# A change to a kernel

A Trainium2 kernel in raw Bass. Each change is traced through the code before it is run; then its result is given, and at the end why.

## The inputs

From the reference program:

~~~python
D_MODEL = 1024
BATCH = 1
SEQ = 512
DEPTH = 2
GRID_W = 64
CTX_LEN = 256
BLK = 128
ROPE_BASE = 10000.0
NORM_EPS = 1e-6
A_HEADS = 8
A_KV_HEADS = 2
A_HD = 64
A_WINDOW = 128
B_HEADS = 4
B_HD = 128
B_CHUNK = 128
B_FORGET_BIAS = 3.0
C_HEADS = 4
C_Q_LORA = 512
C_KV_LORA = 256
C_NOPE = 128
C_ROPE = 64
C_VD = 128
D_HEADS = 4
D_HD = 64
D_VD = 2 * D_HD
N_BRANCH = 4
BRANCH_W = 512
FFN_HIDDEN = ((8 * D_MODEL + 3 * 256 - 1) // (3 * 256)) * 256
IN_SPLITS = (A_HEADS * A_HD, A_KV_HEADS * A_HD, A_KV_HEADS * A_HD,
             B_HEADS * B_HD, B_HEADS * B_HD, B_HEADS * B_HD, 4 * B_HEADS, B_HEADS * B_HD,
             C_Q_LORA, C_KV_LORA, C_ROPE,
             D_HEADS * 2 * D_HD, D_HEADS * 2 * D_HD, D_HEADS * D_VD,
             N_BRANCH * D_MODEL)
IN_OFFSETS = tuple(int(o) for o in np.cumsum(IN_SPLITS)[:-1])
D_IN = sum(IN_SPLITS)
kernel_name = 'hybrid_gated_parallel_mixer_dit'
_drawn_inputs = setup_inputs
def setup_inputs(seed: int = 0) -> dict:
    key = jax.random.key(seed)
    ks = iter(jax.random.split(key, 32))
    f32 = jnp.float32
    def nrm(shape, scale):
        return jax.random.normal(next(ks), shape, f32) * scale
    def gain(shape):
        return 1.0 + nrm(shape, 0.05)
    L = DEPTH
    forget_offset = jnp.repeat(jnp.array([0.0, B_FORGET_BIAS, 0.0, B_FORGET_BIAS], f32), B_HEADS)
    return {
        'x': nrm((BATCH, SEQ, D_MODEL), 1.0),
        'c': nrm((BATCH, D_MODEL), 1.0),
        'ctx': nrm((BATCH, CTX_LEN, D_MODEL), 1.0),
        'c_ctx': nrm((D_MODEL,), 1.0),
        'w_mod': nrm((L, D_MODEL, 6 * D_MODEL), 0.5 * D_MODEL ** -0.5),
        'b_mod': nrm((L, 6 * D_MODEL), 0.01),
        'g_mix_pre': gain((L, D_MODEL)),
        'g_mix_post': gain((L, D_MODEL)),
        'g_ffn_pre': gain((L, D_MODEL)),
        'g_ffn_post': gain((L, D_MODEL)),
        'w_in': nrm((L, D_MODEL, D_IN), D_MODEL ** -0.5),
        'a_sink': nrm((L, A_HEADS), 1.0),
        'b_gate_bias': nrm((L, 4 * B_HEADS), 0.1) + forget_offset,
        'c_g_q': gain((L, C_Q_LORA)),
        'c_g_kv': gain((L, C_KV_LORA)),
        'c_w_uq': nrm((L, C_Q_LORA, C_HEADS * (C_NOPE + C_ROPE)), C_Q_LORA ** -0.5),
        'c_w_uk': nrm((L, C_KV_LORA, C_HEADS * C_NOPE), C_KV_LORA ** -0.5),
        'c_w_uv': nrm((L, C_KV_LORA, C_HEADS * C_VD), C_KV_LORA ** -0.5),
        'd_lam_q1': nrm((L, D_HD), 0.1),
        'd_lam_k1': nrm((L, D_HD), 0.1),
        'd_lam_q2': nrm((L, D_HD), 0.1),
        'd_lam_k2': nrm((L, D_HD), 0.1),
        'd_g_sub': gain((L, D_VD)),
        'w_branch': nrm((L, N_BRANCH, BRANCH_W, D_MODEL), BRANCH_W ** -0.5),
        'w_out': nrm((L, D_MODEL, D_MODEL), D_MODEL ** -0.5),
        'w_gate_up': nrm((L, D_MODEL, 2 * FFN_HIDDEN), D_MODEL ** -0.5),
        'w_down': nrm((L, FFN_HIDDEN, D_MODEL), FFN_HIDDEN ** -0.5),
    }
def setup_inputs(seed=0):
    import zlib
    import numpy as np
    out = dict(_drawn_inputs(seed))
    spreads = {}
    factors = {'a_sink': 200.0,
     'c_g_q': 8.0,
     'c_g_kv': 8.0,
     'd_lam_q1': 5.803,
     'd_lam_k1': 200.0,
     'd_lam_q2': 30.207,
     'd_g_sub': 16.793}
    for name, (base, spread) in spreads.items():
        noise = np.random.default_rng([zlib.crc32(name.encode()), seed]).standard_normal(out[name].shape)
        drawn = base * np.exp(spread * noise) if base else spread * noise
        out[name] = jnp.asarray(drawn.astype(out[name].dtype))
    for name, factor in factors.items():
        out[name] = (out[name] * factor).astype(out[name].dtype)
    return out
~~~

## The kernel

This version passes the check below. Parts that the changes do not touch are left out, as marked.

~~~python
from contextlib import ExitStack
from itertools import chain
import numpy as np
import concourse.bass as bass
from concourse import mybir
ALU = mybir.AluOpType
ACT = mybir.ActivationFunctionType
AX = mybir.AxisListType.X
F32 = mybir.dt.float32
F32R = mybir.dt.float32r
BF16 = mybir.dt.bfloat16
P = 128
D_MODEL, SEQ, CTX_LEN, DEPTH, GRID_W, ROPE_BASE = 1024, 512, 256, 2, 64, 10000.0
TOK = CTX_LEN + SEQ
NT = TOK // P
CT = CTX_LEN // P
KD = D_MODEL // P
# ... lines 18 to 20 left out
HD = 128
C_NOPE, C_ROPE = 128, 64
# ... lines 23 to 25 left out
BW = 512
# ... lines 27 to 39 left out
UNIT = 2048
WT = TOK
# ... lines 42 to 45 left out
    def __init__(self, layer, name, n, nt, kc, lat, x, kind, dst=None):
        self.layer, self.name, self.n, self.nt, self.kc, self.lat = layer, name, n, nt, kc, lat
        self.x, self.kind, self.dst = x, kind, dst
        self.last = self.early = False
        self.halves = 1 if lat else 2
def groups_of(phase):
    kind, _, arg = phase
# ... lines 53 to 59 stand in the diff
    def behind(self, at):
        return [i for i in range(self.per * at, self.per * (at + 1)) if i < self.end - self.first]
    def rest(self, weight_units):
        return range(min(self.per * weight_units, self.end - self.first), self.end - self.first)
def plan():
    phases = [("setup", 0, None), ("load_x", 0, None), ("mod", 0, None)]
# ... lines 66 to 103 left out
    unit = tile = hid = merged = 0
    last = None
# ... lines 106 to 113 left out
    last.last = True
    for before, (kind, _, groups) in zip(phases, phases[1:]):
        if before[0] in ("norm_mix", "norm_ffn", "split_merged"):
# ... lines 117 to 119 left out
    for at, name, l, first, end, tile in ((0, "misc", 0, 8, 15, 4), (0, "d_q", 0, 15, 21, 20), (0, "w_out", 0, 21, 24, 24),
                                          (0, "up0", 1, 0, 11, 0), (1, "misc", 1, 11, 18, 4), (1, "d_q", 1, 18, 24, 20)):
# ... lines 122 to 126 left out
    first = whole if g.name in SQUARED else 1 if peel or g.early else 0
    end = whole - (1 if g.last and g.n % 2 == 0 else 0)
# ... lines 129 to 136 left out
        end = 0
# ... lines 138 to 149 left out
    return sum(fill_quota(l, kind, j) for j in range(i + 1)) // (3 * KD)
# ... lines 151 to 166 left out
def build(nc, x, c, ctx_in, c_ctx, w_mod, b_mod, g_mix_pre, g_mix_post, g_ffn_pre, g_ffn_post, w_in, a_sink,
          b_gate_bias, c_g_q, c_g_kv, c_w_uq, c_w_uk, c_w_uv, d_lam_q1, d_lam_k1, d_lam_q2, d_lam_k2, d_g_sub,
          w_branch, w_out, w_gate_up, w_down, rope_cos, rope_sin, out):
    phases, n_units, background = plan()
    stack = ExitStack()
    with stack:
        def sb(name, shape, dt=F32):
            return stack.enter_context(nc.sbuf_tensor(name, shape, dt))
        def sem(name):
            return stack.enter_context(nc.semaphore(name))
        ident, ones = sb("ident", [P, P]), sb("ones", [P, P])
# ... lines 178 to 182 left out
        silu_c = sb("silu_c", [P, KD, 2])
# ... lines 184 to 189 left out
        lam_s = sb("lam_s", [P, DEPTH, 2])
# ... lines 191 to 194 left out
        mean, root = sb("mean", [P, NT]), sb("root", [P, NT])
# ... lines 196 to 207 left out
        u_base = nc.sbuf_base - 2 * KD * WT * 4
        w_raw = [sb(f"w_raw{i}", [P, UNIT]) for i in range(2)]
        w_hi = [sb(f"w_hi{i}", [P, UNIT], F32R) for i in range(2)]
        w_lo = [sb(f"w_lo{i}", [P, UNIT], F32R) for i in range(2)]
        NX = 33
        space = sb("space", [P, NX, WT])
# ... lines 214 to 225 left out
        mod_ring = [words(0, 3 * UNIT)[:, i * UNIT:(i + 1) * UNIT] for i in range(3)] + \
            [words(16, 5 * UNIT)[:, i * UNIT:(i + 1) * UNIT] for i in range(5)]
        first_part = nc.alloc_sbuf_tensor_at("first_part", [P, 8, 2, 256], F32, offset=u_base)
        def back_raw(bk, slot):
            return words(bk.tile, 2 * UNIT)[:, slot * UNIT:(slot + 1) * UNIT]
        def back_part(bk, slot):
# ... lines 232 to 237 stand in the diff
        c_st = words(29, 2 * HEADS * (HD + 1)).rearrange("p (d h n) -> p d h n", d=2, h=HEADS)
        B_TWO = words(8, 6 * BW).rearrange("p (r s h n) -> p r s h n", r=3, s=2, h=HEADS)
# ... lines 240 to 253 left out
        ps = stack.enter_context(nc.psum_tensor("ps", [P, 8, 512], F32))
# ... lines 255 to 259 left out
        vectors_in, scalars_in, bcast_in = sem("vectors_in"), sem("scalars_in"), sem("bcast_in")
        mod_landed = [sem(f"mod_landed{i}") for i in range(8)]
# ... lines 262 to 267 stand in the diff
        acc_free = [sem("acc_free0"), sem("acc_free1")]
        gate_silu, hid_ready, hid_hi_done, hid_split = (sem("gate_silu"), sem("hid_ready"), sem("hid_hi_done"),
# ... lines 270 to 273 left out
        square_done, square_used, sums_ready = sem("square_done"), sem("square_used"), sem("sums_ready")
        mean_ready, root_ready, diag_ready, rstd_ready = (sem("mean_ready"), sem("root_ready"), sem("diag_ready"),
                                                          sem("rstd_ready"))
        scaled, shifted, split_hi, split_lo = sem("scaled"), sem("shifted"), sem("split_hi"), sem("split_lo")
        h_loaded, h_stored, x_loaded = sem("h_loaded"), sem("h_stored"), [sem(f"x_loaded{t}") for t in range(NT)]
# ... lines 279 to 298 left out
        lf_abs, lf_log, lf_ready, cum_ready = sem("lf_abs"), sem("lf_log"), sem("lf_ready"), sem("cum_ready")
# ... lines 300 to 302 left out
            def did(self, ins):
                ins.then_inc(self.sem, 1)
                self.n += 1
            def wait(self):
                self.eng.wait_ge(self.sem, self.n)
        class Phases:
            def __init__(self, eng):
                self.eng, self.n = eng, 0
            def end(self):
# ... lines 312 to 320 left out
        def toks(lat):
            return LAT if lat else ALL
# ... lines 323 to 344 left out
        def norm_spec(kind, l):
            q = l == DEPTH - 1
            if kind == "norm_mix":
                return [(list(range(8, 16)), KD, False, lambda k, s: gain[:, l, 0, k, s:s + 1],
                         lambda k, s: mod_t[:, l, k, s:s + 1], (u_hi, u_lo), FFN_SCR)]
            if kind == "norm_ffn":
                return [(list(range(0, 8)), KD, q, lambda k, s: gain[:, l, 2, k, s:s + 1],
                         lambda k, s: mod_t[:, l, 24 + k, s:s + 1], (u_hi, u_lo), (16, 17, 18, 19, 20))]
            if kind == "norm_c":
                return [([12, 13], 2, False, lambda k, s: vec[:, l, ROWS["c_g_kv"] + k:ROWS["c_g_kv"] + k + 1],
                         None, (ckv_hi, ckv_lo), (14, 15, 24, 25, 26)),
                        (list(range(8, 12)), 4, q, lambda k, s: vec[:, l, ROWS["c_g_q"] + k:ROWS["c_g_q"] + k + 1],
                         None, (cq_hi, cq_lo), (14, 15, 24, 25, 26))]
            if kind == "post_mix":
                return [(list(range(8, 16)), KD, q, lambda k, s: gain[:, l, 1, k, s:s + 1], None, 0, (16, 17, 18, 19, 20))]
            return [(list(range(0, 8)), KD, q, lambda k, s: gain[:, l, 3, k, s:s + 1], None, 8, FFN_SCR)]
        def squared_before(kind, l):
            return kind != "norm_c"
# ... lines 363 to 443 left out
        def _(sp):
# ... lines 445 to 455 left out
            def load_unit(g, it, s):
# ... lines 457 to 490 left out
                elif name.startswith("uq"):
                    width, first = (C_NOPE, 0) if name == "uq_nope" else (C_ROPE, C_NOPE)
# ... lines 493 to 511 left out
                elif name == "w_out":
                    quarters(r8, w_out[l].rearrange("(k p) n -> p k n", p=P)[:, :, cols(0, 256, 256)])
                else:
                    first = COL["gates"] + D_MODEL * int(name[5]) if name.startswith("gates") else COL[name]
# ... lines 516 to 529 stand in the diff
            def flush():
                while rest:
                    load_back(*rest.pop(0))
            for index, phase in enumerate(phases):
                groups = groups_of(phase)
                bk = background.get(index)
                for g in groups:
                    def unit(it, s):
                        if g is not groups_in_order[0]:
                            load_unit(g, it, s)
                        if bk is not None and isinstance(it, int) and g.u0 - groups[0].u0 + s + 2 * it == 1:
                            sp.wait_ge(others_end, 3 * index)
                            sp.wait_ge(pe_end, index)
# ... lines 543 to 553 left out
                if bk is not None:
                    rest += [(bk, 0, i) for i in bk.rest(sum(g.n for g in groups))]
            sp.wait_ge(out_stored, 16 * (SEQ // P))
# ... lines 557 to 571 stand in the diff
                pe.wait_ge(back_summed, bk.b0 + i + 1 + 2 * bk.per * it)
                for j in range(2):
                    last = part_product(back_part(bk, (bk.b0 + i) % 2), j, 4 * (bk.first + i) + 8 * bk.per * it)
# ... lines 575 to 586 left out
            def early_unit(g):
                pe.wait_ge(w_lo_done, g.u0 + 1)
# ... lines 589 to 596 left out
            def gemm_unit(g, it, s, bk, at):
                slot = (g.u0 + s) % 2
                early = g.early and isinstance(it, int) and 2 * it + s == 0
                if not early:
                    pe.wait_ge(w_lo_done, g.u0 + s + 2 * it + 1)
# ... lines 602 to 613 left out
            def gemm(groups, bk):
                for g in groups:
# ... lines 616 to 619 left out
                        n.ysp += 1
                    pairs(pe, g, lambda it, s: gemm_unit(g, it, s, bk, g.u0 - groups[0].u0), peel=bk is not None)
# ... lines 622 to 643 stand in the diff
                        pe.wait_ge(tr_copied, n.tr - 1)
                    for i, tile in enumerate(src):
# ... lines 646 to 649 left out
            def fill_products(g, fill_bank):
                x_hi, x_lo = X[g.x]
                for v in range(g.n):
                    slot = (g.u0 + v) % 2
                    wv = [w[:, 0:g.kc * g.nt * P].rearrange("p (k n) -> p k n", k=g.kc)
                          for w in (w_hi[slot], w_lo[slot])]
                    pe.wait_ge(w_lo_done, g.u0 + v + 1)
                    for j in range(g.nt):
                        for half in range(g.halves):
# ... lines 659 to 661 left out
                            cols = fill_cols(g, half)
# ... lines 663 to 856 left out
            for index, (kind, l, arg) in enumerate(phases):
                if kind == "gemm":
                    gemm(arg, background.get(index))
                elif kind == "mod":
                    pe.wait_ge(vectors_in, 16 * 10 * DEPTH)
                    for ll in range(DEPTH):
                        nc.tensor.transpose(ps[:, ll, 0:N_ROWS], vec_rows[0:N_ROWS, ll, :],
# ... lines 864 to 878 stand in the diff
                        for half in range(2):
                            i = n.tr
                            if i >= 2:
                                pe.wait_ge(tr_copied, i - 1)
                            for b in range(4):
                                k = 4 * half + b
                                last = nc.tensor.transpose(ps[:, 4 + i % 2, b * P:(b + 1) * P],
                                                           x_tok[:, t, k * P:(k + 1) * P], ident[:, :])
# ... lines 887 to 894 stand in the diff
                        n.hi += sum(spec[1] for spec in norm_spec(kind, l))
                elif kind == "split_merged":
                    early_unit(phases[index + 1][2][0])
                elif kind.startswith("prep_"):
                    if kind != "prep_b":
                        transposes(v_blocks(kind, l))
                    else:
# ... lines 902 to 909 left out
                        nc.tensor.transpose(ps[0:48, 2, 0:P], r_in[:, :].rearrange("p d t h -> p (d t h)"),
                                            ident[:, :]).then_inc(r_turned, 1)
# ... lines 912 to 940 left out
        def _(act):
            ph, n, own = Phases(act), Counts(), Order(act, act_step)
            A = nc.scalar.activation
            def split(g, it, s):
                slot, u = (g.u0 + s + 1) % 2, g.u0 + s + 2 * it + 1
                if isinstance(u, int) and u >= n_units:
                    return
                act.wait_ge(w_landed[slot], 64 * ((g.u0 + s + 1) // 2 + 1) + 64 * it)
                if not (isinstance(u, int) and u < 2):
                    act.wait_ge(acc_ready, g.t0 + g.nt * s + 2 * g.nt * it)
                A(w_hi[slot][:, :], w_raw[slot][:, :], ACT.Copy).then_inc(w_hi_done, 1)
# ... lines 952 to 1025 left out
            def squares(kind, l, spec, following):
                src, chunks, lat, _, shift, dst, scr = spec
                tok = toks(lat)
                if not squared_before(kind, l):
                    for k in range(chunks):
                        square(k, scr, lat, chunk_at(src[k], lat), chunk_at)
                n.sq += chunks - 1
                n.mean += 1
                if kind.startswith("post"):
                    if squares_next(kind, l):
                        for k in range(chunks):
                            act.wait_ge(split_lo, n.low + k + 1)
                            square(k, scr, lat, chunk_at(dst + k, lat), chunk_at)
                    n.low += chunks
                if kind.startswith("post"):
                    n.chunk += chunks
                    return
                if kind != "norm_c":
                    split(following, 0, 0)
                hi, _ = dst
                for k in range(chunks):
                    i = n.chunk
                    act.wait_ge(scaled, i + 1)
                    tmp = space[:, scr[3 + k % 2], :]
                    if shift is None:
                        A(hi[:, k, tok], tmp[:, tok], ACT.Copy).then_inc(split_hi, 1)
                    else:
                        for sg, seg in segments(lat):
                            last = A(hi[:, k, seg], tmp[:, seg], ACT.Identity, bias=shift(k, sg))
                        last.then_inc(split_hi, 1)
                    n.chunk += 1
# ... lines 1057 to 1152 left out
            def mlstm(l, groups):
# ... lines 1154 to 1176 left out
                def exps(k):
# ... lines 1178 to 1186 left out
                    A(b_ex[:, i % 2], b_arg[:, i % 2], ACT.Exp).then_inc(m_ex, 1)
# ... lines 1188 to 1199 left out
                for k, (_, _, want, _) in enumerate(steps):
# ... lines 1201 to 1203 left out
                    if want:
                        act.wait_ge(m_wt, n.lstm_w + 1)
                        A(b_wts, ps[:, 3, :].rearrange("p (h n) -> p h n", h=HEADS), ACT.Copy).then_inc(m_wts, 1)
# ... lines 1207 to 1214 left out
                for tile in range(HEADS):
                    act.wait_ge(acc_free[0], (t0 + 1 + HEADS * halves) // 2)
                    act.wait_ge(acc_free[1], (t0 + HEADS * halves) // 2)
# ... lines 1218 to 1222 left out
            for index, (kind, l, arg) in enumerate(phases):
                if kind == "gemm":
# ... lines 1225 to 1232 stand in the diff
                        A(vec[:, ll, :], ps[:, ll, 0:N_ROWS], ACT.Copy).then_inc(tr_copied, 1)
                    n.tr += DEPTH
                    act.wait_ge(tr_copied, n.tr)
                    own.did(A(silu_c[:, :, 0], vec[:, 0, ROWS["c_ctx"]:ROWS["c_ctx"] + KD], ACT.Silu))
                    own.did(A(silu_c[:, :, 1], vec[:, 0, ROWS["c"]:ROWS["c"] + KD], ACT.Silu))
                    own.wait()
# ... lines 1239 to 1249 stand in the diff
                        act.dma_start(gbias[:, ll, :], b_gate_bias[ll:ll + 1, :].partition_broadcast(P)).then_inc(bcast_in, 16)
                        for i, src in enumerate((d_lam_q1, d_lam_k1, d_lam_q2, d_lam_k2)):
                            act.dma_start(lam_in[:, ll, i, :], src[ll:ll + 1, :].partition_broadcast(P)).then_inc(bcast_in, 16)
                    n.tr += 2 * NT
                elif kind in ("norm_mix", "norm_ffn", "norm_c", "post_mix", "post_ffn"):
# ... lines 1255 to 1257 left out
                    if kind in ("norm_mix", "norm_ffn"):
                        first = 8 if kind == "norm_mix" else 0
                        act.dma_start(h_dram[:, :, :], space[:, first:first + 8, :]).then_inc(h_stored, 16)
# ... lines 1261 to 1265 left out
                elif kind.startswith("prep_"):
                    blocks = v_blocks(kind, l)
                    for i, (srcs, t) in enumerate(blocks):
                        act.wait_ge(tr_ready, n.tr + 1)
                        bank = ps[:, 4 + n.tr % 2, :]
                        if kind == "prep_b" and len(srcs) == 4:
                            A(vaug[:, t, :, 0:HD], bank.rearrange("p (h n) -> p h n", h=HEADS),
                              ACT.Copy).then_inc(tr_copied, 1)
                        elif kind == "prep_b":
                            A(gates[:, t, :], bank[:, 0:16], ACT.Copy).then_inc(tr_copied, 1)
                        elif kind == "prep_a":
                            A(av_tok[:, t, :], bank[:, 0:P], ACT.Copy).then_inc(tr_copied, 1)
                        else:
                            A(v_tok[:, t, :], bank, ACT.Copy).then_inc(tr_copied, 1)
                        n.tr += 1
                    if kind == "prep_b":
                        act.wait_ge(lf_abs, DEPTH + l + 1)
                        own.did(A(ls[:, :, :, :], ls[:, :, :, :], ACT.Exp, scale=-1.0))
                        own.wait()
                        A(ls[:, :, :, :], ls[:, :, :, :], ACT.Ln, bias=1.0).then_inc(lf_log, 1)
# ... lines 1286 to 1291 left out
                elif kind == "gate_b":
                    n.tr += NT - (CT if l == DEPTH - 1 else 0)
                    tok = toks(l == DEPTH - 1)
                    for slot in range(2):
                        act.wait_ge(g_stored[slot], 16 * ((n.staged + 1 - slot) // 2))
# ... lines 1297 to 1311 left out
        def _(dve):
            ph, n, own = Phases(dve), Counts(), Order(dve, dve_step)
            V = nc.vector
            def split(g, it, s):
                slot, u = (g.u0 + s + 1) % 2, g.u0 + s + 2 * it + 1
                if isinstance(u, int) and u >= n_units:
                    return
                dve.wait_ge(w_hi_done, u + 1)
                V.tensor_tensor(w_lo[slot][:, :], w_raw[slot][:, :], w_hi[slot][:, :].bitcast(F32),
                                ALU.subtract).then_inc(w_lo_done, 1)
            def gemm_unit(g, it, s, bk, at):
# ... lines 1323 to 1328 left out
                for j in range(g.nt):
                    t = g.t0 + g.nt * s + j
                    if g.kind == "swiglu" and j == 1:
# ... lines 1332 to 1337 left out
                        dve.sem_inc(acc_free[t % 2], 1)
                    elif g.kind == "add":
                        dve.wait_ge(acc_ready, t + 1 + g.nt * 2 * it)
                        dst = tile_at(dst_tile(g, it, s, j), g.lat)
                        V.tensor_tensor(dst, dst, acc(t % 2, g.lat), ALU.add).then_inc(acc_free[t % 2], 1)
                    elif g.kind == "merge":
                        i, _ = g.dst
                        tile = g.nt * (2 * it + s) + j
                        dve.wait_ge(acc_ready, t + 1)
                        if i == 1:
                            dve.wait_ge(acc_free[0], (g.t0 + 1) // 2)
                            dve.wait_ge(acc_free[1], g.t0 // 2)
# ... lines 1350 to 1358 left out
                        dve.sem_inc(acc_free[t % 2], 1)
            def scalars():
                dve.wait_ge(bcast_in, 16 * 6 * DEPTH)
                own.did(V.tensor_scalar(nsink[:, :, :], sink[:, :, :], -1.0, None, ALU.mult))
                for ll in range(DEPTH):
                    own.did(V.tensor_tensor(lam_in[:, ll, 0:4:2, :], lam_in[:, ll, 0:4:2, :],
                                            lam_in[:, ll, 1:4:2, :], ALU.mult))
                    own.wait()
                    V.reduce_sum(lam_s[:, ll, :], lam_in[:, ll, 0:4:2, :], AX).then_inc(lf_abs, 1)
            def chunk_sums(part, raw, unit):
                for k in range(KD):
                    if k:
                        dve.wait_ge(sum_step, 2 * KD * unit + 2 * k)
                    for sg in range(2):
                        w = raw[:, k * 256:(k + 1) * 256]
                        if k == 0:
                            ins = V.tensor_scalar(part[:, sg], w, silu_c[:, 0, sg:sg + 1], None, ALU.mult)
                        else:
                            ins = V.scalar_tensor_tensor(part[:, sg], w, silu_c[:, k, sg:sg + 1], part[:, sg],
                                                         ALU.mult, ALU.add)
                        ins.then_inc(sum_step, 1)
                dve.wait_ge(sum_step, 2 * KD * unit + 2 * KD)
            def back_sums(bk, it, i):
                q = bk.b0 + i + 2 * bk.per * it
                slot = (bk.b0 + i) % 2
# ... lines 1384 to 1394 stand in the diff
                                                ("g_ffn_post", 5))):
                    if not first < (m + 1) * KD <= end:
                        continue
                    md = mod_t[:, ll, m * KD:(m + 1) * KD, :]
                    if m in (1, 4):
                        own.did(V.tensor_scalar(gain[:, ll, gi], md, 1.0, None, ALU.add))
                        own.wait()
                        md = gain[:, ll, gi]
                    gv = vec[:, ll, ROWS[name]:ROWS[name] + KD].unsqueeze(2).to_broadcast([P, KD, 2])
                    own.did(V.tensor_tensor(gain[:, ll, gi], md, gv, ALU.mult))
                own.wait()
            def add_square(k, scr, lat):
                if k == 0:
                    return
                dve.wait_ge(square_done, n.sq + n.mean + k + 1)
                if k > 1:
# ... lines 1411 to 1433 stand in the diff
                    (1, slice(TOK // 2, TOK), ps[:, 7, 0:TOK // 2])]
# ... lines 1435 to 1717 left out
                n.lstm += len(steps)
            n.lstm_m = 0
# ... lines 1720 to 1726 stand in the diff
                if kind == "gemm":
                    bk = background.get(index)
                    for g in arg:
                        def unit(it, s):
# ... lines 1731 to 1735 left out
                            if isinstance(it, int):
                                ropes(arg, g.u0 - arg[0].u0 + 2 * it + s)
# ... lines 1738 to 1757 stand in the diff
                        own.did(V.tensor_tensor(neg_lam[:, ll:ll + 1], lam_s[:, ll, 1:2], lam_s[:, ll, 0:1],
                                                ALU.subtract))
# ... lines 1760 to 1764 left out
                elif kind == "load_x":
                    for t in range(NT):
                        for half in range(2):
                            dve.wait_ge(tr_ready, n.tr + 1)
                            V.tensor_copy(space[:, 8 + 4 * half:12 + 4 * half, t * P:(t + 1) * P],
                                          ps[:, 4 + n.tr % 2, :].rearrange("p (k n) -> p k n", k=4)).then_inc(
                                              tr_copied, 1)
# ... lines 1772 to 1778 stand in the diff
                        dve.wait_ge(tr_copied, n.tr)
                        own.did(V.tensor_tensor(gates[:, :, :], gates[:, :, :],
                                                gbias[:, l, :].unsqueeze(1).to_broadcast([P, NT, 16]), ALU.add))
# ... lines 1782 to 1785 left out
                        dve.sem_inc(lf_abs, 1)
# ... lines 1787 to 1791 left out
                        dve.sem_inc(lf_ready, 1)
# ... lines 1793 to 1799 left out
                        dve.sem_inc(r_ready, 1)
# ... lines 1801 to 1820 left out
                elif kind == "split_merged":
                    tok = toks(l == DEPTH - 1)
# ... lines 1823 to 1837 left out
        def _(pool):
            ph, n, own = Phases(pool), Counts(), Order(pool, pool_step)
            G = nc.gpsimd
            def gemm(groups):
                if groups[-1].name == "branch1":
                    tok = toks(groups[0].lat)
                    for h in range(HEADS):
                        n.ysp += 1
                        pool.wait_ge(y_hi_done, n.ysp)
                        G.tensor_tensor(y_lo[:, h, tok], space[:, 16 + h, tok], y_hi[:, h, tok].bitcast(F32),
                                        ALU.subtract).then_inc(y_split, 1)
                kind = ROPES_OF.get(groups[0].name)
                if kind is not None:
                    cos, _, _, t2 = rope_space(kind)
                    n.ropes_in += 32
                    pool.wait_ge(rope_in, n.ropes_in)
                    first = n.rope
# ... lines 1855 to 1863 left out
                for g in groups:
                    if g.kind == "merge" and g.dst[0] != 1:
                        tok = toks(g.lat)
# ... lines 1867 to 1872 left out
                    if g.kind == "swiglu":
                        def body(it, s):
                            hid = g.h0 + s + 2 * it
                            k = s + 2 * it
                            tok = toks(g.lat)
# ... lines 1878 to 1880 left out
                            G.tensor_copy(hid_hi[:, kk, tok], src).then_inc(hid_hi_done, 1)
                            pool.wait_ge(hid_hi_done, hid + 1)
# ... lines 1883 to 1895 stand in the diff
                for k in range(chunks if kind.startswith("post") else 0):
                    pool.wait_ge(scaled, n.chunk + k + 1)
                    G.tensor_tensor(space[:, dst + k, tok], space[:, dst + k, tok], space[:, scr[3 + k % 2], tok],
                                    ALU.add).then_inc(split_lo, 1)
                n.chunk += chunks
            def mlstm(l):
# ... lines 1902 to 1904 left out
                for k, (d, ch, want, first) in enumerate(steps):
                    if want:
# ... lines 1907 to 1913 left out
                            own.wait()
                            G.tensor_tensor(h_out, h_out, b_num[:, :, 0:HD], ALU.add).then_inc(m_h, 1)
# ... lines 1916 to 1922 stand in the diff
                    own.did(G.memset(mask[:, :, :], 0.0))
# ... lines 1924 to 1932 left out
                                                base=0, pattern=[[-sign, P]], channel_multiplier=sign))
                    own.wait()
# ... lines 1935 to 1945 stand in the diff
                    for _ in range(len(attend_jobs(l, arg[0])) // HEADS):
# ... lines 1947 to 1978 left out
~~~

## The check

Each version is built for the chip and then run in the instruction-level simulator with its race detector on. The run must end, and the outputs must be finite and agree with the reference within bounds. A version can fail by a data race, a semaphore race, a deadlock, NaN or inf, wrong values, a read of memory that it has not written, or a refusal by the build. The simulator fills memory that was never written with NaN and refuses most reads of bytes that still belong to an earlier tile.

## Change 1, to the kernel above

~~~diff
--- before.py
+++ after.py
@@ -53,7 +53,8 @@
     return arg if kind in ("gemm", "mlstm") else [arg[1]] if kind == "attend" else []
 PARKED1 = 6
 SQUARED = ("w_out", "down1")
-PE_MOD = 4
+MOD_DVE = (3, 5)
+MOD_PE = (0, 1, 2, 4, 6, 7)
 class Background:
     def __init__(self, layer, first, end, per, b0, tile):
         self.layer, self.first, self.end, self.per, self.b0, self.tile = layer, first, end, per, b0, tile
@@ -232,6 +233,7 @@
             return words(bk.tile, 2 * UNIT + 1024)[:, 2 * UNIT + slot * 512:2 * UNIT + slot * 512 + 512].rearrange(
                 "p (s n) -> p s n", s=2)
         vec_rows = space[:, 29, WT - DEPTH * P:WT].rearrange("p (l n) -> p l n", l=DEPTH)
+        mod_rows = nc.alloc_sbuf_tensor_at("mod_rows", [P, 2048], F32, offset=u_base + 4096 * 4)
         x_tok = nc.alloc_sbuf_tensor_at("x_tok", [P, NT, D_MODEL], F32, offset=u_base + KD * WT * 4)
         vaug = words(20, NT * HEADS * (HD + 1)).rearrange("p (t h n) -> p t h n", t=NT, h=HEADS)
         hacc = words(4, NT * BW).rearrange("p (t n) -> p t n", t=NT)
@@ -262,6 +264,7 @@
         back_landed = [sem(f"back_landed{i}") for i in range(2)]
         back_summed, back_used, first_summed = sem("back_summed"), sem("back_used"), sem("first_summed")
         sum_step = sem("sum_step")
+        row_ready, row_copied = sem("row_ready"), sem("row_copied")
         w_landed = [sem(f"w_landed{i}") for i in range(2)]
         w_hi_done, w_lo_done = sem("w_hi_done"), sem("w_lo_done")
         acc_ready = sem("acc_ready")
@@ -516,14 +519,14 @@
                     first += PARKED1 * P if name == "gates1_rest" else 0
                     quarters(r8, win[:, :, cols(first, 256, 256)])
             groups_in_order = [g for phase in phases for g in groups_of(phase)]
-            load_unit(groups_in_order[0], 0, 0)
             tokens = [ctx_in[0, t * P:(t + 1) * P, :] for t in range(CT)] + \
                      [x[0, t * P:(t + 1) * P, :] for t in range(SEQ // P)]
             for t in range(NT):
                 sp.dma_start(x_tok[:, t, :], tokens[t]).then_inc(x_loaded[t], 16)
             load_vectors(sp, 1)
-            sp.wait_ge(vectors_in, 16 * 10 * DEPTH)
             for i in range(8):
+                if i == 6:
+                    load_unit(groups_in_order[0], 0, 0)
                 sp.dma_start(mod_ring[i].rearrange("p (k n) -> p k n", k=KD), mod_cols(0, i * 256)).then_inc(
                     mod_landed[i], 16)
             rest = []
@@ -557,15 +560,22 @@
         @block.tensor
         def _(pe):
             ph, n = Phases(pe), Counts()
-            def mod_product(unit, j, cols):
+            def mod_product(i):
                 for k in range(KD):
-                    last = nc.tensor.matmul(ps[:, 7, cols], unit[:, k * 256 + j * P:k * 256 + (j + 1) * P],
-                                            silu_c[:, k, :], start=k == 0, stop=k == KD - 1)
-                return last
-            def part_product(part, j, at):
+                    last = nc.tensor.matmul(ps[0:2, i // 2, i % 2 * 256:i % 2 * 256 + 256], silu_c[:, k, :],
+                                            mod_ring[i][:, k * 256:(k + 1) * 256], start=k == 0, stop=k == KD - 1)
+                last.then_inc(row_ready, 1)
+            def mod_columns(at):
+                pe.wait_ge(row_copied, at + 1)
+                for j in range(2):
+                    col = 4 * MOD_PE[at] + 2 * j
+                    nc.tensor.transpose(ps[:, 5, col:col + 2],
+                                        mod_rows[0:2, MOD_PE[at] * 256 + j * P:MOD_PE[at] * 256 + (j + 1) * P],
+                                        ident[0:2, 0:2])
+            def part_product(part, j, at, bank=7):
                 for s in range(2):
                     col = 2 * j + s + at
-                    last = nc.tensor.matmul(ps[:, 7, slice(col, col + 1) if isinstance(col, int) else bass.ds(col, 1)],
+                    last = nc.tensor.matmul(ps[:, bank, slice(col, col + 1) if isinstance(col, int) else bass.ds(col, 1)],
                                             part[:, s, j * P:(j + 1) * P], ones[:, 0:1], start=True, stop=True)
                 return last
             def back_unit(bk, it, i):
@@ -622,22 +632,24 @@
                 if bk is not None:
                     for i in bk.rest(sum(g.n for g in groups) - 1):
                         back_unit(bk, 0, i)
-            def squares(spec):
-                for src, chunks, lat, *rest in spec:
-                    n.sq += chunks - 1
-                    pe.wait_ge(square_used, n.sq)
-                    if n.mean:
-                        pe.wait_ge(mean_ready, n.mean)
-                    for t in range(CT if lat else 0, NT):
-                        last = nc.tensor.matmul(ps[:, 4, t:t + 1], space[:, rest[-1][2], t * P:(t + 1) * P],
-                                                ones[:, 0:1], start=True, stop=True)
-                    last.then_inc(sums_ready, 1)
-                    n.mean += 1
-                    pe.wait_ge(diag_ready, n.mean)
-                    for b, a0, a1 in ([(0, CTX_LEN, TOK)] if lat else [(0, 0, TOK // 2), (1, TOK // 2, TOK)]):
-                        last = nc.tensor.matmul(ps[:, 6 + b, 0:a1 - a0], ones[:, :], space[:, rest[-1][2], a0:a1],
-                                                start=True, stop=True)
-                    last.then_inc(rstd_ready, 1)
+            def sums(spec):
+                src, chunks, lat, *rest = spec
+                n.sq += chunks - 1
+                pe.wait_ge(square_used, n.sq)
+                if n.mean:
+                    pe.wait_ge(mean_ready, n.mean)
+                for t in range(CT if lat else 0, NT):
+                    last = nc.tensor.matmul(ps[:, 4, t:t + 1], space[:, rest[-1][2], t * P:(t + 1) * P],
+                                            ones[:, 0:1], start=True, stop=True)
+                last.then_inc(sums_ready, 1)
+                n.mean += 1
+            def spread(spec):
+                src, chunks, lat, *rest = spec
+                pe.wait_ge(diag_ready, n.mean)
+                for b, a0, a1 in ([(0, CTX_LEN, TOK)] if lat else [(0, 0, TOK // 2), (1, TOK // 2, TOK)]):
+                    last = nc.tensor.matmul(ps[:, 6 + b, 0:a1 - a0], ones[:, :], space[:, rest[-1][2], a0:a1],
+                                            start=True, stop=True)
+                last.then_inc(rstd_ready, 1)
             def transposes(blocks):
                 for src, t in blocks:
                     if n.tr >= 2:
@@ -864,15 +876,21 @@
                                             ident[0:N_ROWS, 0:N_ROWS]).then_inc(tr_ready, 1)
                     n.tr += DEPTH
                     pe.wait_ge(scalars_in, 1)
-                    for i in range(8):
+                    spec = norm_spec("norm_mix", 0)[0]
+                    for at, i in enumerate(MOD_PE):
                         pe.wait_ge(mod_landed[i], 16)
-                        if i >= PE_MOD:
-                            pe.wait_ge(first_summed, i - PE_MOD + 1)
+                        mod_product(i)
+                        if at:
+                            mod_columns(at - 1)
+                        if at == 1:
+                            sums(spec)
+                        if at == 3:
+                            spread(spec)
+                    for at, i in enumerate(MOD_DVE):
+                        pe.wait_ge(first_summed, at + 1)
                         for j in range(2):
-                            if i < PE_MOD:
-                                mod_product(mod_ring[i], j, slice(4 * i + 2 * j, 4 * i + 2 * j + 2))
-                            else:
-                                part_product(first_part[:, i, :, :], j, 4 * i)
+                            part_product(first_part[:, i, :, :], j, 4 * i, 5)
+                    mod_columns(len(MOD_PE) - 1)
                 elif kind == "load_x":
                     for t in range(NT):
                         pe.wait_ge(x_loaded[t], 16)
@@ -887,8 +905,9 @@
                             last.then_inc(tr_ready, 1)
                             n.tr += 1
                 elif kind in ("norm_mix", "norm_ffn", "norm_c", "post_mix", "post_ffn"):
-                    for spec in norm_spec(kind, l):
-                        squares([spec])
+                    for spec in norm_spec(kind, l) if index > 3 else ():
+                        sums(spec)
+                        spread(spec)
                     if kind in ("norm_mix", "norm_ffn"):
                         early_unit(phases[index + 1][2][0])
                     elif kind == "norm_c":
@@ -1225,8 +1244,6 @@
                     gemm(l, arg)
                 elif kind == "setup":
                     load_vectors(act, 0)
-                    act.wait_ge(w_landed[0], 64)
-                    A(w_hi[0][:, :], w_raw[0][:, :], ACT.Copy).then_inc(w_hi_done, 1)
                 elif kind == "mod":
                     act.wait_ge(tr_ready, n.tr + DEPTH)
                     for ll in range(DEPTH):
@@ -1239,11 +1256,19 @@
                     act.sem_inc(scalars_in, 1)
                     for k in range(KD):
                         square(k, FFN_SCR, False, chunk_at(8 + k, False), chunk_at)
-                    for ll in range(DEPTH):
-                        act.wait_ge(lf_abs, ll + 1)
-                        own.did(A(lam_s[:, ll, :], lam_s[:, ll, :], ACT.Exp))
-                    own.wait()
-                    act.sem_inc(scalars_in, 1)
+                    for at, i in enumerate(MOD_PE):
+                        act.wait_ge(row_ready, at + 1)
+                        A(mod_rows[0:2, i * 256:(i + 1) * 256], ps[0:2, i // 2, i % 2 * 256:i % 2 * 256 + 256],
+                          ACT.Copy).then_inc(row_copied, 1)
+                        if at == 3:
+                            for ll in range(DEPTH):
+                                act.wait_ge(lf_abs, ll + 1)
+                                own.did(A(lam_s[:, ll, :], lam_s[:, ll, :], ACT.Exp))
+                            own.wait()
+                            act.sem_inc(scalars_in, 1)
+                        if at == 4:
+                            act.wait_ge(w_landed[0], 64)
+                            A(w_hi[0][:, :], w_raw[0][:, :], ACT.Copy).then_inc(w_hi_done, 1)
                 elif kind == "load_x":
                     for ll in range(DEPTH):
                         act.dma_start(sink[:, ll, :], a_sink[ll:ll + 1, :].partition_broadcast(P)).then_inc(bcast_in, 16)
@@ -1384,11 +1409,11 @@
                 if not isinstance(it, int) or q >= 2:
                     dve.wait_ge(back_used, q - 1)
                 dve.wait_ge(back_landed[slot], 16 * ((bk.b0 + i) // 2 + 1) + 16 * bk.per * it)
-                chunk_sums(back_part(bk, slot), back_raw(bk, slot), 8 - PE_MOD + q)
+                chunk_sums(back_part(bk, slot), back_raw(bk, slot), len(MOD_DVE) + q)
                 dve.sem_inc(back_summed, 1)
-            def modulation(ll, first, end):
+            def modulation(ll, first, end, bank=7):
                 own.did(V.tensor_tensor(mod_t[:, ll, first:end],
-                                        ps[:, 7, 2 * first:2 * end].rearrange("p (f s) -> p f s", s=2),
+                                        ps[:, bank, 2 * first:2 * end].rearrange("p (f s) -> p f s", s=2),
                                         vec[:, ll, first:end].unsqueeze(2).to_broadcast([P, end - first, 2]), ALU.add))
                 own.wait()
                 for gi, (name, m) in enumerate((("g_mix_pre", 1), ("g_mix_post", 2), ("g_ffn_pre", 4),
@@ -1411,23 +1436,33 @@
                     dve.wait_ge(square_used, n.sq + k - 1)
                 total = space[:, scr[2], toks(lat)]
                 V.tensor_tensor(total, total, space[:, scr[k % 2], toks(lat)], ALU.add).then_inc(square_used, 1)
-            def norm(kind, l, spec, following):
-                src, chunks, lat, gn, shift, dst, scr = spec
-                tok = toks(lat)
-                diag = space[:, scr[2], :].rearrange("p (t n) -> p t n", t=NT)
+            def norm_mean(spec):
+                src, chunks, lat, *_ = spec
                 t0 = CT if lat else 0
-                for k in range(0 if squared_before(kind, l) else chunks):
-                    add_square(k, scr, lat)
                 n.sq += chunks - 1
                 dve.wait_ge(sums_ready, n.mean + 1)
                 V.tensor_scalar(mean[:, t0:], ps[:, 4, t0:NT], 1.0 / (chunks * P), EPS, ALU.mult,
                                 ALU.add).then_inc(mean_ready, 1)
                 n.mean += 1
-                if following is not None:
-                    split(following, 0, 0)
+            def norm_diag(spec):
+                lat, scr = spec[2], spec[6]
+                t0 = CT if lat else 0
+                diag = space[:, scr[2], :].rearrange("p (t n) -> p t n", t=NT)
                 dve.wait_ge(root_ready, n.mean)
                 V.tensor_tensor(diag[:, t0:], ident[:, :].unsqueeze(1).to_broadcast([P, NT - t0, P]),
                                 root[:, t0:].unsqueeze(2).to_broadcast([P, NT - t0, P]), ALU.mult).then_inc(diag_ready, 1)
+            def norm(kind, l, spec, following, made):
+                src, chunks, lat, gn, shift, dst, scr = spec
+                tok = toks(lat)
+                for k in range(0 if squared_before(kind, l) else chunks):
+                    add_square(k, scr, lat)
+                if not made:
+                    norm_mean(spec)
+                    if following is not None:
+                        split(following, 0, 0)
+                    norm_diag(spec)
+                elif following is not None:
+                    split(following, 0, 0)
                 dve.wait_ge(rstd_ready, n.mean)
                 parts = [(1, LAT, ps[:, 6, 0:SEQ])] if lat else [
                     (0, CTX, ps[:, 6, 0:CTX_LEN]), (1, slice(CTX_LEN, TOK // 2), ps[:, 6, CTX_LEN:TOK // 2]),
@@ -1720,7 +1755,7 @@
             n.lstm_w = 0
             for index, (kind, l, arg) in enumerate(phases):
                 if kind == "norm_mix" and l == 0:
-                    modulation(0, 0, 16)
+                    modulation(0, 0, 16, 5)
                 bk = background.get(index - 1)
                 if bk is not None:
                     modulation(bk.layer, 2 * bk.first, 2 * bk.end)
@@ -1738,20 +1773,23 @@
                         pairs(dve, g, unit, peel=bk is not None)
                     for i in bk.rest(sum(g.n for g in arg)) if bk is not None else ():
                         back_sums(bk, 0, i)
-                elif kind == "setup":
-                    dve.wait_ge(w_hi_done, 1)
-                    V.tensor_tensor(w_lo[0][:, :], w_raw[0][:, :], w_hi[0][:, :].bitcast(F32),
-                                    ALU.subtract).then_inc(w_lo_done, 1)
                 elif kind == "mod":
                     n.tr += DEPTH
                     for k in range(KD):
                         add_square(k, FFN_SCR, False)
                     dve.wait_ge(scalars_in, 1)
-                    for i in range(PE_MOD, 8):
+                    spec = norm_spec("norm_mix", 0)[0]
+                    norm_mean(spec)
+                    for at, i in enumerate(MOD_DVE):
                         dve.wait_ge(mod_landed[i], 16)
-                        chunk_sums(first_part[:, i, :, :], mod_ring[i], i - PE_MOD)
+                        chunk_sums(first_part[:, i, :, :], mod_ring[i], at)
                         dve.sem_inc(first_summed, 1)
-                    scalars()
+                        if at == 0:
+                            norm_diag(spec)
+                            scalars()
+                    dve.wait_ge(w_hi_done, 1)
+                    V.tensor_tensor(w_lo[0][:, :], w_raw[0][:, :], w_hi[0][:, :].bitcast(F32),
+                                    ALU.subtract).then_inc(w_lo_done, 1)
                     dve.wait_ge(scalars_in, 2)
                     for ll in range(DEPTH):
                         lam_init = 0.8 - 0.6 * float(np.exp(-0.3 * ll))
@@ -1772,7 +1810,8 @@
                             n.tr += 1
                 elif kind in ("norm_mix", "norm_ffn", "norm_c", "post_mix", "post_ffn"):
                     for spec in norm_spec(kind, l):
-                        norm(kind, l, spec, phases[index + 1][2][0] if kind in ("norm_mix", "norm_ffn") else None)
+                        norm(kind, l, spec, phases[index + 1][2][0] if kind in ("norm_mix", "norm_ffn") else None,
+                             index == 3)
                 elif kind.startswith("prep_"):
                     n.tr += len(v_blocks(kind, l))
                     if kind == "prep_b":
@@ -1883,13 +1922,16 @@
                             G.tensor_tensor(hid_lo[:, kk, tok], src, hid_hi[:, kk, tok].bitcast(F32),
                                             ALU.subtract).then_inc(hid_split, 1)
                         pairs(pool, g, body)
-            def norm(kind, l, spec):
-                src, chunks, lat, _, _, dst, scr = spec
-                tok = toks(lat)
+            def roots():
                 n.mean += 1
                 pool.wait_ge(mean_ready, n.mean)
                 G.tensor_tensor(root[:, :], mean[:, :], half_neg[:, 0:1].to_broadcast([P, NT]),
                                 ALU.pow).then_inc(root_ready, 1)
+            def norm(kind, l, spec, made):
+                src, chunks, lat, _, _, dst, scr = spec
+                tok = toks(lat)
+                if not made:
+                    roots()
                 if kind.startswith("post"):
                     n.h_in += 1
                     pool.wait_ge(h_loaded, 16 * n.h_in)
@@ -1916,7 +1958,7 @@
                         n.lstm_w += 1
                 n.lstm += len(steps)
             n.lstm_w = 0
-            for kind, l, arg in phases:
+            for index, (kind, l, arg) in enumerate(phases):
                 if kind == "setup":
                     own.did(G.memset(ident[:, :], 0.0))
                     own.did(G.memset(ones[:, :], 1.0))
@@ -1935,11 +1977,13 @@
                     own.did(G.tensor_copy(ident_b[:, :], ident[:, :]))
                     own.did(G.tensor_copy(mask_b[:, :, :], mask[:, :, :]))
                     own.wait()
+                elif kind == "mod":
+                    roots()
                 elif kind == "gemm":
                     gemm(arg)
                 elif kind in ("norm_mix", "norm_ffn", "norm_c", "post_mix", "post_ffn"):
                     for spec in norm_spec(kind, l):
-                        norm(kind, l, spec)
+                        norm(kind, l, spec, index == 3)
                 elif kind == "mlstm":
                     mlstm(l)
                 elif kind == "attend" and arg[0] == "d":
~~~

### Trace

1. Hunks in order:
 - `PE_MOD` becomes `MOD_DVE = (3, 5)` and `MOD_PE = (0, 1, 2, 4, 6, 7)`.
 - `mod_rows` is new: 2048 words at `u_base + 16384`.
 - `row_ready` and `row_copied` are new semaphores.
 - SP drops its `vectors_in` wait and moves the first `load_unit` before ring 6.
 - PE `mod_product(i)` writes `ps[0:2, i // 2, ...]`. `mod_columns` transposes into bank 5. `part_product` gains `bank`.
 - `squares` splits into `sums` (bank 4) and `spread` (banks 6, 7), both called inside "mod" for the first norm.
 - ACT copies rows to `mod_rows`, and its setup weight split moves into "mod".
 - DVE: `modulation` gains `bank`, and `norm` splits into `norm_mean` and `norm_diag`. `MOD_DVE` sums and the moved `w_lo` split follow.
 - Pool: `roots()` runs in "mod". Norms at index 3 skip the part already made.

2. Does `mod_rows` overlap live bytes? `first_part` is 8*2*256*4 = 16384 bytes at `u_base`, ending where `mod_rows` starts. `mod_rows` ends at 24576, and `x_tok` starts at KD*WT*4 = 24576. The three are adjacent and disjoint.

3. Who writes `mod_rows` before PE reads it? ACT copy number at+1 increments `row_copied`, and `mod_columns(at)` waits for at+1. For at=0 it reads columns 0:256 and for at=5 it reads 1792:2048, each written by the matching copy. Columns for units 3 and 5 are never read.

4. Are column numbers right? Unit 4 gives `col` 16 and 18, units 3 and 5 start at 12 and 20, and unit 7 gives 28 and 30. `modulation(0, 0, 16, 5)` reads 0:32, all written. The product is silu.T @ w with shape [2, 256]. Each half transposes with a 2x2 identity to [128, 2], columns indexed by s, which matches the `(f s)` view.

5. Operand legality: stationary `silu_c[:, k, :]` is [128, 2], moving is [128, 256] fp32, and output is 1 KiB of one bank. ACT reads fp32 PSUM from partition 0. The transpose output is fp32. All fit.

6. Is there a wait cycle? PE at=1 waits `row_copied` 1, then `square_used` 7. ACT finishes eight squares and copies row 0, and DVE does the additions first. DVE `norm_mean` waits `sums_ready` 1, Pool makes roots, DVE sums unit 3, then makes diag. PE at=3 waits `diag_ready` 1. ACT at=3 waits `row_ready` 4, issued before `spread`, and `lf_abs` 2, made by `scalars()` after diag. ACT at=4 waits `row_ready` 5, after `spread`. DVE then waits `first_summed`-free paths, `w_hi_done` 1 and `scalars_in` 2. No cycle shows.

7. Do counts stay aligned? `chunk_sums` units are 0 and 1, so `sum_step` ends at 32. Background unit q=0 uses `len(MOD_DVE) + q` = 2 and begins at 32. PE, DVE and Pool each advance `n.mean` once for the first norm, and the skip at index 3 matches phases setup, load_x, mod, norm_mix. PE keeps its `n.hi` line.

8. Is the diag overwrite safe? `norm_diag` writes `scr[2]`, which PE read for sums. The chain `sums_ready`, `mean_ready`, `root_ready` precedes it. `spread` then waits `diag_ready`, and banks 6 and 7 are not rewritten in "mod". Modulation results moved to bank 5, so the held rstd banks survive.

9. Does the removed `vectors_in` wait protect memory? Ring slots 3 to 7 fill tile 16 plus 10240 words, ending 256 words into tile 29. `vec_rows` starts at word 512 of tile 29. There is no overlap, and PE has its own `vectors_in` wait. Ring loads, however early, do not touch the rows.

10. Is the moved unit-0 split ordered? ACT waits `w_landed[0]` 64, and DVE waits `w_hi_done` 1. The next splits in norm_mix concern slot 1 and follow on each queue. The waits inside `load_unit` are left out.

11. Bank 5 last held a load_x transpose read by DVE. `mod_columns(0)` waits `row_copied` 1, behind ACT squares of the copied tiles. The `square` wait body is left out, but the phase end stands between as well. DVE reads bank 5 only in the next phase, and the phase-end mechanism is left out; the old bank 7 read rested on the same hand-over, also with final PE work carrying no increment.

12. Banks 0 and 1 held the vector transposes. PE waits `scalars_in` 1, issued after ACT's copies finish, so the first product is ordered.

13. Do the row products share banks with a reader? Units 0 and 1 both use bank 0, at 0:256 and 256:512. Units 6 and 7 both use bank 3. Units 2 and 4 have banks 1 and 2 alone. PE order is product(0), `row_ready` 1, wait `mod_landed[1]`, product(1), and only then `mod_columns(0)` with the first `row_copied` wait. ACT on `row_ready` 1 reads bank 0, partitions 0:2. So nothing orders ACT's read against PE's eight writes of product(1) in the same bank and quadrant.

14. Does an earlier wait order the second pair? Before product(7), PE runs `mod_columns(3)`, which waits `row_copied` 4. The copy of unit 6 is copy 5. ACT's read of bank 3, columns 0:256, may run while PE writes columns 256:512. `mod_landed[7]` is a DMA completion and says nothing about ACT. The pair stays open.

15. Does disjointness of bytes close it? The Trainium skill's PSUM page says that TensorE writing and ScalarE reading one bank and quadrant at once collide even at disjoint columns, and asks for guarding by bank and quadrant. Values alone would survive in a byte-exact model: product(0) is complete when the `start` of product(1) clears only written bits. Timing may also separate them, since ring 7 lands after ring 6 and ACT begins late behind the squares.

16. Weighing: arithmetic, counts, space and wait chains close. The open place is the unordered PE write against the ACT read in bank 0, met first, and again in bank 3. It is a PSUM bank conflict if order rather than measured overlap is judged. A data race is forecast, with some room for a pass if only overlapping bytes or actual coincidence count.

Verdict before the run: it fails with a data race (chance of passing: 42 in 100).

### Result

The version failed with a data race.

~~~text
PsumBankConflict: PSUM bank conflict (core 0): Activation READ(ps) and the earlier PE WRITE(ps) both use PSUM bank 0, partitions 0-31, and nothing orders them: the earlier instruction is PE instruction #66 and engine Activation is only synchronized with PE instructions through #58.
Prior Instruction I-1459 :  PE Matmult out=[dt.float32@ps_set+256:[[4096, 2], [1, 256]]] in=[dt.float32@space_set+3840:[[25344, 128], [1, 256]], dt.float32@silu_c_set+14:[[16, 128], [1, 2]]] start_tensor_calc=False stop_tensor_calc=True tile_size=(128, 32) tile_position=(0, 0)  update:S[row_ready]++1
Current Instruction I-16777 : ACT Activation wait:S[row_ready]>=1 out=[dt.float32@mod_rows_58_set:[[2048, 2], [1, 256]]] in=[dt.float32@ps_set:[[4096, 2], [1, 256]], 0, 1, 0] func=ActivationFunctionType.Copy  update:S[row_copied]++1
~~~

## Trying a fix

Steps 13 and 14 found it. PE instruction #66, at `ps_set+256`, ends the eight writes of product(1); Activation's wait `row_ready` >= 1 covers only through #58, the end of product(0). Bank 0 needs separation, and bank 3 holds the same slip for units 6 and 7.

~~~diff
--- before.py
+++ after.py
@@ -561,7 +561,7 @@
         def _(pe):
             ph, n = Phases(pe), Counts()
-            def mod_product(i):
+            def mod_product(at, i):
                 for k in range(KD):
-                    last = nc.tensor.matmul(ps[0:2, i // 2, i % 2 * 256:i % 2 * 256 + 256], silu_c[:, k, :],
+                    last = nc.tensor.matmul(ps[0:2, at % 4, 0:256], silu_c[:, k, :],
                                             mod_ring[i][:, k * 256:(k + 1) * 256], start=k == 0, stop=k == KD - 1)
                 last.then_inc(row_ready, 1)
@@ -880,5 +880,5 @@
                     for at, i in enumerate(MOD_PE):
                         pe.wait_ge(mod_landed[i], 16)
-                        mod_product(i)
+                        mod_product(at, i)
                         if at:
                             mod_columns(at - 1)
@@ -1259,5 +1259,5 @@
                     for at, i in enumerate(MOD_PE):
                         act.wait_ge(row_ready, at + 1)
-                        A(mod_rows[0:2, i * 256:(i + 1) * 256], ps[0:2, i // 2, i % 2 * 256:i % 2 * 256 + 256],
+                        A(mod_rows[0:2, i * 256:(i + 1) * 256], ps[0:2, at % 4, 0:256],
                           ACT.Copy).then_inc(row_copied, 1)
                         if at == 3:
~~~

Consecutive products now use different banks. Bank 0 is reused at position 4 after `mod_columns(2)` waited for `row_copied` 3, and bank 1 at position 5 after `row_copied` 4, so the old readers are finished. The final `mod_columns` waits for all six copies. No count, wait or space changes. The remaining risk is a fault that the first one hid: the moved weight split, the earlier ring loads, or the left-out hand-over of bank 5 and `mod_rows`. These look sound, so a pass is likelier. Chance of passing: 77 in 100.

The patched version passed the check.

The run confirms that separate banks remove the conflict, with the copies reading where the products write. It is a cure without a new wait: the copy of one unit may still overlap the next product, and nothing of the change is given up. The pair in bank 3 was mended in the same patch and never tested alone; the patched version was not run on a chip. "These look sound" rested partly on left-out lines.

## Why change 1 failed

The rule comes from the message and from the Trainium skill's PSUM page: a TensorE write and a ScalarE read in one bank and quadrant must be ordered, even at disjoint columns. Before the change the products went to bank 7, and no printed ACT line copied them out between products; DVE read them in the next phase. The page measured `PSUM_COLLISION` with wrong read data, so a chip is exposed when the two accesses overlap.

The trace in hindsight. Steps 13 and 14 decided it and hold; the patched version has neither pair.

The result settles step 15's doubt: the checker objects to unordered accesses to one bank even at disjoint bytes. Steps 10 and 11 leaned partly on left-out lines: the `load_unit` waits, the `square` body and the phase end. The first message does not test them; the passing run showed no fault there.

To carry over. When matrix products move to PSUM rows that another engine copies out, map each product to its bank and quadrant. Check that each copy and every other product there are ordered, even if the columns differ: the product waits for the copy, or the copy waits for the product.
